# A change to a kernel

A Trainium2 kernel in raw Bass. Each change is traced through the code before it is run; then its result is given, and at the end why.

## The inputs

From the reference program:

~~~python
D_MODEL = 1024
BATCH = 1
SEQ = 1024
DEPTH = 1
GRID_W = 64
CTX_LEN = 256
D_MIX = D_MODEL
D_MLSTM = D_MIX // 2
D_CONV = D_MIX - D_MLSTM
M_HEADS = 4
V_DIM = D_MLSTM // M_HEADS
QK_DIM = V_DIM // 2
D_QK = M_HEADS * QK_DIM
N_GATES = 4 * M_HEADS
CHUNK = 128
CONV_WIDTH = 31
N_EXPERTS = 64
TOP_K = 8
D_EXPERT = D_MODEL // 4
D_SHARED = D_EXPERT
ROUTE_SCALE = 2.5
EXPERT_BLOCK = 128
EPS = 1e-6
IN_SPLITS = (D_QK, 2 * D_QK, 2 * D_QK + D_MLSTM, 2 * D_QK + 2 * D_MLSTM,
             2 * D_QK + 2 * D_MLSTM + N_GATES, 2 * D_QK + 2 * D_MLSTM + N_GATES + D_CONV)
D_IN = 2 * D_QK + 2 * D_MLSTM + N_GATES + 2 * D_CONV
CHUNK_2 = 64
LEFT_CHUNKS = 8
BAND = LEFT_CHUNKS + 1
ATTN_HEADS = 8
HEAD_DIM = 64
D_ATTN = ATTN_HEADS * HEAD_DIM
MAX_REL = 256
REL_FUTURE = CHUNK_2 - 1
N_REL = REL_FUTURE + MAX_REL + 1
D_SSM = D_MODEL // 2
SSM_GROUP = 16
SSM_GROUPS = D_SSM // SSM_GROUP
SSM_STATE = 64
STEP_MIN = 0.001
STEP_MAX = 0.1
N_BRANCH = 2
N_GROUPS = 4
TOP_K_2 = 2
def setup_inputs(seed=0):
    out = dict(first_inputs(seed))
    for name, value in second_inputs(seed + 1).items():
        if name != "x":
            out[name + "_2"] = value
    return out
def setup_inputs(seed=0):
    import zlib
    import numpy as np
    out = dict(_drawn_inputs(seed))
    spreads = {}
    factors = {'conv_ln_b': 2.819,
     'mix_norm_gain_2': 3.657,
     'b_gate_2': 8.0,
     'q_gain_2': 8.0,
     'k_gain_2': 5.985,
     'rel_bias_2': 5.44,
     'ssm_lambda_re_2': 64.0,
     'ssm_log_step_2': 18.887,
     'ssm_b_re_2': 31.728,
     'ssm_b_im_2': 24.624,
     'ssm_c_re_2': 28.848,
     'ssm_c_im_2': 24.952,
     'b_glu_2': 23.275,
     'group_bias_2': 46.705,
     'expert_bias_2': 33.413,
     'ssm_lambda_im_2': 6.289,
     'ffn_norm_gain_2': 4.721}
    for name, (base, spread) in spreads.items():
        noise = np.random.default_rng([zlib.crc32(name.encode()), seed]).standard_normal(out[name].shape)
        drawn = base * np.exp(spread * noise) if base else spread * noise
        out[name] = jnp.asarray(drawn.astype(out[name].dtype))
    for name, factor in factors.items():
        out[name] = (out[name] * factor).astype(out[name].dtype)
    return out
~~~

## The kernel

This version passes the check below. Parts that the changes do not touch are left out, as marked.

~~~python
import math
from contextlib import ExitStack
import concourse.bass as bass
from concourse import mybir
F32 = mybir.dt.float32
F32R = mybir.dt.float32r
I32 = mybir.dt.int32
ACT = mybir.ActivationFunctionType
ALU = mybir.AluOpType
AX_X = mybir.AxisListType.X
P = 128
D = 1024
KD = D // P
T = 1024
# ... lines 15 to 37 left out
        self.sem, self.n = nc.alloc_semaphore(name), 0
    def then(self, ins):
        self.n += 1
        return ins.then_inc(self.sem, 1)
# ... lines 42 to 51 left out
    sb = lambda name, shape, dt=F32: nc.alloc_sbuf_tensor(name, shape, dt)
    s.psum = nc.alloc_psum_tensor("psum", [P, 8 * 512], F32)
    s.bank = [s.psum[:, i * 512:(i + 1) * 512] for i in range(8)]
    s.ident = sb("ident", [P, P])
# ... lines 56 to 64 left out
    s.x_at = -(-nc.sbuf_base // 32) * 32
# ... lines 66 to 81 left out
def sem(s, name):
    s.sems.append(s.nc.alloc_semaphore(name))
    return s.sems[-1]
# ... lines 85 to 203 left out
        self.s, self.at, self.slots, self.part, self.gain_row = s, at, slots, part, gain_row
# ... lines 205 to 207 left out
    def load(self, pool):
        A, s = self.s.A, self.s
        src = A["w_ada"][0].rearrange("(h k p) n -> h p k n", p=P, h=2)
        for h in range(2):
            c0 = (2 + 3 * h) * D
            pool.dma_start(s.gpost[:, h, :], A["b_ada"][0:1, c0:c0 + D].to_broadcast([P, D])).then_inc(self.rows_in, 16)
        n_gain = 0
        for q in range(2 * self.TILES):
            j, kh = divmod(q, 2)
            if q >= 2:
                pool.wait_ge(self.ada_used, q - 1)
            c0 = 2 * D + j * 512
            pool.dma_start(self.slots[q % 2], src[kh][:, :, c0:c0 + 512]).then_inc(self.ada_in[q % 2], 16)
            if kh == 0 and (2 + j // 2) % 3 == 2:
                if n_gain:
                    pool.wait_ge(self.finished, n_gain if n_gain < 3 else self.TILES - 1)
                name = ("g_post_mix", "g_post_ffn")[n_gain // 2]
                pool.dma_start(self.gain_row[:, :], A[name][0:1, (j % 2) * 512:(j % 2) * 512 + 512].to_broadcast([P, 512])).then_inc(self.gain_in, 16)
                n_gain += 1
# ... lines 227 to 232 left out
        to = self.part[:, j % 2, :]
# ... lines 234 to 265 left out
def stage_norm(s, name, src, n_tiles, dst, gain, shift, loaded=None, rows_to=None, sums=None, keep=None):
# ... lines 267 to 273 left out
        normed, turned, moved_a, moved_v = (sem(s, f"{name}_{x}") for x in ("normed", "turned", "moved_a", "moved_v"))
# ... lines 275 to 342 left out
        turned, moved_a, moved_v, kept, src_kept, shift_set = (sem(s, f"{name}_{x}") for x in ("turned", "moved_a", "moved_v", "kept", "src_kept", "shift_set"))
        split = lambda x: x.rearrange("p (q k) -> p k q", k=KD)
        whole = lambda x: x.rearrange("p (k q) -> p k q", k=KD)
# ... lines 346 to 427 left out
    for j, before in reversed(list(enumerate((8, 10, 12, 14, 16, 18, 42, 45)))):
# ... lines 429 to 436 left out
    for kind, _, _ in plan:
        count[kind in by_act] += 1
        place.append(count[kind in by_act])
# ... lines 440 to 442 left out
        w_in = A["w_in"][0].rearrange("(k p) n -> p k n", p=P)
# ... lines 444 to 460 left out
                def load(slot, c0, signal, to=0, n=512):
                    for k in range(0, KD, 4):
                        sp.dma_start(ring[:, slot, k:k + 4, to:to + n], w_in[:, k:k + 4, c0:c0 + n]).then_inc(signal, 16)
# ... lines 464 to 676 left out
    sb = lambda name, shape: s.mixer.enter_context(nc.sbuf_tensor(name, shape, F32))
# ... lines 678 to 694 left out
    s.E, s.EM, s.MX, s.EI, s.EN, s.WS, s.EA = (sb(n, [P, STEPS, 2, H1]) for n in ("E", "EM", "MX", "EI", "EN", "WS", "EA"))
    s.M = sb("M", [P, STEPS + 1, 2, H1])
    s.NMT = sb("NMT", [NCOL, P])
def stage_mlstm(s):
# ... lines 699 to 709 left out
    with nc.sbuf_tensor("neg_mask", [P, 2, P], F32) as neg_mask, \
# ... lines 711 to 720 left out
        with nc.Block() as block:
# ... lines 722 to 790 left out
            def _(act):
# ... lines 792 to 800 left out
                for u, (j, d, h) in enumerate(units):
# ... lines 802 to 804 left out
                    if v >= 0:
# ... lines 806 to 808 left out
                        act.activation(inter[:, v % 2, :], s.bank[2 + v % 2][:, 256:256 + W], ACT.Copy,
                                       scale=s.EI[:, j, d, h:h + 1]).then_inc(inter_ready, 1)
# ... lines 811 to 865 left out
def stage_mix(s):
    nc, A = s.nc, s.A
    N = 512
    with nc.sbuf_tensor("sqh", [P, NT, D_V], F32) as sqh, nc.sbuf_tensor("norm_g", [P, D_V], F32) as norm_g, \
# ... lines 870 to 872 left out
        h_ready, turned, moved_v, moved_a = (sem(s, f"x_{x}") for x in ("h_ready", "turned", "moved_v", "moved_a"))
        mean_done, centred, squared, var_done, y_inv, y_root, y_ready = (sem(s, f"x_{x}") for x in ("mean_done", "centred", "squared", "var_done", "y_inv", "y_root", "y_ready"))
# ... lines 875 to 959 left out
class Post:
    def __init__(self, s, name, y, post, stack, loaded=None, x_back=None):
# ... lines 962 to 964 left out
        self.ss = stack.enter_context(s.nc.sbuf_tensor(f"{name}_pss", [P, NT], F32))
        self.summed, self.inverted, self.rooted, self.scaled, self.x_summed = (
            sem(s, f"{name}_p_{x}") for x in ("summed", "inverted", "rooted", "scaled", "x_summed"))
        self.added = [sem(s, f"{name}_p_added_{x}") for x in ("v", "p")]
    def scalar(self, act, t):
        one = self.ss[:, t:t + 1]
# ... lines 971 to 986 left out
    def vector(self, dve, t):
        one = self.ss[:, t:t + 1]
# ... lines 989 to 999 left out
def stage_out(s, name, src_T, src_low, w_src, post, x_src=None, bias_src=None, src_high=None):
    nc = s.nc
    with ExitStack() as stack:
        sb = lambda n, shape: stack.enter_context(nc.sbuf_tensor(f"{name}_{n}", shape, F32))
        with nc.sbuf_tensor(f"{name}_w_low", [P, KD, D], F32) as w_low:
            pass
        w, w_high = sb("w", [P, KD, D]), sb("w_high", [P, KD, D])
# ... lines 1007 to 1012 left out
        w_in = [sem(s, f"{name}_w_in{i}") for i in range(KD // 2)]
# ... lines 1014 to 1017 left out
        R = lambda ap: ap.bitcast(F32R)
# ... lines 1019 to 1022 left out
        with nc.Block() as block:
            @block.sync
            def _(sp):
                src = w_src.rearrange("(k p) n -> p k n", p=P)
# ... lines 1027 to 1076 left out
            def _(dve):
                for k in range(0, KD, 2):
                    src_part(dve, k)
                    dve.wait_ge(w_cut, k // 2 + 1)
                    dve.tensor_tensor(R(w_low[:, k:k + 2, :]), w[:, k:k + 2, :], w_high[:, k:k + 2, :], ALU.subtract).then_inc(w_ready, 1)
# ... lines 1082 to 1085 left out
                for i in range(2 * NT):
                    t, n = divmod(i, 2)
                    dve.wait_ge(done, i + 1)
                    if inline and n == 0 and t >= SLOTS:
                        dve.wait_ge(inline.added[t % 2], (t - SLOTS) // 2 + 1)
                    cols = slice(n * 512, (n + 1) * 512)
                    other = b[:, cols] if bias_src is not None else s.x[:, t, cols]
                    to = y[:, t % SLOTS, cols] if post is not None else s.x[:, t, cols]
# ... lines 1094 to 1097 left out
                    inline.vector(dve, NT - 1)
class Moe:
    def __init__(self, s, name, E, K, F):
        self.name, self.E, self.K, self.F = name, E, K, F
        self.NB = T * K // P + E
        nc = s.nc
# ... lines 1104 to 1129 stand in the diff
    with nc.sbuf_tensor("w_router", [P, KD, E], F32) as w, nc.sbuf_tensor("b_router", [P, E], F32) as b, \
            nc.sbuf_tensor("score", [P, NT, E], F32) as score, nc.sbuf_tensor("biased", [P, NT, E], F32) as biased, \
            nc.sbuf_tensor("rest", [P, NT, E], F32) as rest, nc.sbuf_tensor("top", [P, NT, 8], F32) as top, \
            nc.sbuf_tensor("wsum", [P, NT], F32) as wsum:
        w_in, logits_done, scored = sem(s, "r_w_in"), sem(s, "r_logits_done"), sem(s, "r_scored")
        with nc.Block() as block:
            @block.sync
            def _(sp):
                sp.dma_start(w[:, :, :], A["w_router"][0].rearrange("(p k) e -> p k e", p=P)).then_inc(w_in, 16)
                sp.dma_start(b[:, :], A["b_router"][0:1, :].to_broadcast([P, E])).then_inc(w_in, 16)
                shared.load(sp)
            @block.tensor
            def _(pe):
                pe.wait_ge(w_in, 32)
# ... lines 1144 to 1149 left out
            def _(act):
                act.wait_ge(logits_done, 1)
                act.activation(score[:, :, :], s.bank[0][:, :].rearrange("p (t e) -> p t e", e=E), ACT.Sigmoid).then_inc(scored, 1)
# ... lines 1153 to 1169 left out
def stage_dispatch(s, mo, gate, mask, start, idx_g, idx_s, row_w, side=None):
    nc = s.nc
    E, K, NB, name = mo.E, mo.K, mo.NB, mo.name
    with nc.sbuf_tensor(f"{name}_key", [P, NT, E], F32) as key, nc.sbuf_tensor(f"{name}_blocks", [P, E], F32) as blocks, \
            nc.sbuf_tensor(f"{name}_before", [P, NT + 1, E], F32) as before, nc.sbuf_tensor(f"{name}_ends", [P, E + 1], F32) as ends, \
            nc.sbuf_tensor(f"{name}_base", [P, E], F32) as base, nc.sbuf_tensor(f"{name}_keys", [P, NT, 8], F32) as keys, \
            nc.sbuf_tensor(f"{name}_dest", [P, NT, K], I32) as dest, nc.sbuf_tensor(f"{name}_pair", [P, NT, K, 3], F32) as pair, \
            nc.sbuf_tensor(f"{name}_hit", [P, E], F32) as hit, nc.sbuf_tensor(f"{name}_tok_i", [P, NT], I32) as tok_i, \
            nc.sbuf_tensor(f"{name}_empty_i", [P, P], I32) as empty_i, nc.sbuf_tensor(f"{name}_empty", [P, P, 3], F32) as empty, \
            nc.sbuf_tensor(f"{name}_back", [P, P, 3], F32) as back:
        ranks_done, keys_ready, empty_ready, table_set = (sem(s, f"{name}_{x}") for x in ("ranks_done", "keys_ready", "empty_ready", "table_set"))
        scattered, read_back, turned, iotas = (sem(s, f"{name}_{x}") for x in ("scattered", "read_back", "tab_turned", "iotas"))
        with nc.Block() as block:
            @block.gpsimd
# ... lines 1184 to 1190 stand in the diff
                    for k in range(K):
                        pool.indirect_dma_start(mo.table, bass.IndirectOffsetOnAxis(ap=dest[:, t, k:k + 1], axis=0),
                                                pair[:, t, k, :], None, bounds_check=NB * P - 1).then_inc(scattered, 16)
            @block.sync
            def _(sp):
                sp.wait_ge(empty_ready, 1)
                sp.dma_start(mo.table.rearrange("(b s) c -> b (s c)", s=P),
                             empty[0:NB, :, :].rearrange("b s c -> b (s c)")).then_inc(table_set, 16)
                for e in range(2):
                    mo.load(sp, e, e)
# ... lines 1201 to 1206 left out
            def _(pe):
                pe.matmul(s.bank[0][:, 0:NT * E], s.tri_le[:, :], mask[:, :, :].rearrange("p t e -> p (t e)"), start=True, stop=True)
                pe.matmul(s.bank[1][:, 0:NT * E], s.ones[:, :], mask[:, :, :].rearrange("p t e -> p (t e)"), start=True, stop=True).then_inc(ranks_done, 1)
# ... lines 1210 to 1212 left out
                for c in range(3):
                    last = pe.transpose(s.bank[2][:, c * P:c * P + NB], back[0:NB, :, c], s.ident[0:NB, 0:NB])
                last.then_inc(turned, 1)
            @block.scalar
            def _(act):
                if side:
                    side.scalar(act)
# ... lines 1220 to 1226 stand in the diff
                    for k in range(K):
                        c.then(dve.tensor_copy(pair[:, :, k, col], tok_i[:, :]))
                c.wait(dve)
                dve.tensor_copy(empty[:, :, 1], empty_i[:, :]).then_inc(empty_ready, 1)
                dve.wait_ge(ranks_done, 1)
                c.then(dve.memset(ends[:, 0:1], 0.0))
                c.then(dve.memset(blocks[:, :], 1.0))
                c.then(dve.memset(before[:, 0, :], 0.0))
                c.link(dve, dve.tensor_copy(before[:, 1:NT + 1, :], s.bank[1][:, 0:NT * E].rearrange("p (t e) -> p t e", t=NT)))
                for t in range(2, NT + 1):
                    c.link(dve, dve.tensor_tensor(before[:, t, :], before[:, t, :], before[:, t - 1, :], ALU.add))
# ... lines 1238 to 1246 left out
                for t in range(NT):
# ... lines 1248 to 1252 left out
                    dve.sem_inc(keys_ready, 1)
                    if side and t in side.AFTER:
                        side.multiply(dve, side.AFTER.index(t))
                if side:
                    side.vector(dve)
# ... lines 1258 to 1266 stand in the diff
    E, F, NB, name = mo.E, mo.F, mo.NB, mo.name
    KF = F // P
    R = lambda ap: ap.bitcast(F32R)
    with ExitStack() as stack:
# ... lines 1271 to 1296 stand in the diff
            with eng.Fori(0, E // 4 - 1) as ep:
                end = None
                for b in range(4):
                    end = one(4 * ep + b, b, ep, False, end)
            end = None
            for b in range(4):
                end = one(E - 4 + b, b, E // 4 - 1, b == 3, end)
# ... lines 1304 to 1315 stand in the diff
                    pool.tensor_copy(ig_now[:, :], idx_g[:, bass.ds(g, 1)]).then_inc(ig_set, 1)
                    pool.wait_ge(ig_set, g + 1)
# ... lines 1318 to 1464 stand in the diff
                        cut(e + 1, (b + 1) % 4)
                    lo = first_block(dve, e) if lo is None else lo
                    hi = first_block(dve, e + 1)
# ... lines 1468 to 1478 stand in the diff
    def __init__(self, s, mo, buffers):
        tensor = lambda n, shape: buffers.enter_context(s.nc.sbuf_tensor(n, shape, F32))
        self.s, self.mo = s, mo
        self.ws, self.wsd = tensor("ws", [P, 2, KD, F1]), tensor("wsd", [P, self.KF, D])
        self.silu, self.hid, self.y = tensor("sh_silu", [P, 2, 512]), tensor("sh_hid", [P, self.KF, T]), tensor("sh_y", [P, self.Y, D])
        self.w_in, self.gu_done, self.silu_ready, self.hid_ready, self.down_done, self.moved = (
            sem(s, f"sh_{x}") for x in ("w_in", "gu_done", "silu_ready", "hid_ready", "down_done", "moved"))
        self.stored = [sem(s, f"sh_stored{i}") for i in range(self.Y)]
    def load(self, sp):
        A = self.s.A
        for i, n in enumerate(("ws_gate", "ws_up")):
            src = A[n][0].rearrange("(p k) f -> p k f", p=P)
            sp.dma_start(self.ws[:, i, :, :], src).then_inc(self.w_in, 16)
        sp.dma_start(self.wsd[:, :, :], A["ws_down"][0].rearrange("(k p) d -> p k d", p=P)).then_inc(self.w_in, 16)
    def store(self, sp):
        for t in range(NT):
            sp.wait_ge(self.moved, 2 * (t + 1))
            sp.dma_start(self.mo.acc[t * P:(t + 1) * P, :], self.y[:, t % self.Y, :]).then_inc(self.stored[t % self.Y], 16)
        for slot in range(self.Y):
            sp.wait_ge(self.stored[slot], 16 * NT // self.Y)
    def tensor(self, pe):
        s, KF = self.s, self.KF
        pe.wait_ge(self.w_in, 48)
# ... lines 1502 to 1510 left out
        for i in range(2 * NT):
# ... lines 1512 to 1519 left out
            last.then_inc(self.down_done, 1)
    def scalar(self, act):
        for i in range(2 * self.KF):
            act.wait_ge(self.gu_done, 2 * i + 1)
# ... lines 1524 to 1526 left out
    def multiply(self, dve, i):
        n, f = divmod(i, self.KF)
        dve.wait_ge(self.gu_done, 2 * i + 2)
# ... lines 1530 to 1532 left out
    def vector(self, dve):
        for i in range(2 * NT):
            t, n = divmod(i, 2)
            dve.wait_ge(self.down_done, i + 1)
# ... lines 1537 to 1539 left out
def ffn1(s):
    nc, A = s.nc, s.A
    mo = Moe(s, "moe1", E1, TOP1, F1)
    gain, shift = (lambda k: s.mod[:, 3, k, 0:1]), (lambda k: s.mod[:, 2, k, 0:1])
    x_kept = nc.dram_tensor("x1_kept", (T, D), F32, kind="Internal").ap()
    stage_norm_rows(s, "norm_f", s.hT, gain, shift, mo.rows, x_kept)
# ... lines 1546 to 1553 stand in the diff
            shared = Shared(s, mo, routing)
            stage_route1(s, mo, gate, mask, shared)
            stage_dispatch(s, mo, gate, mask, start, idx_g, idx_s, row_w, shared)
        stage_experts(s, mo, start, idx_g, idx_s, row_w)
    with ExitStack() as stack:
        acc = stack.enter_context(nc.sbuf_tensor("acc_tok", [P, NT, D], F32))
        acc_in = [sem(s, f"acc1_in{t}") for t in range(NT)]
        x_back = [sem(s, f"x1_back{t}") for t in range(NT)]
        post = Post(s, "post_f", acc, 1, stack, x_back=x_back)
        with nc.Block() as block:
            @block.sync
            def _(sp):
                for t in range(NT):
                    sp.dma_start(acc[:, t, :], mo.acc[t * P:(t + 1) * P, :]).then_inc(acc_in[t], 16)
# ... lines 1568 to 1590 left out
N_REL = FUTURE + MAX_REL + 1
REXT = P - 1 + KEYS
GRP, SG, SP_ = 32, 16, 64
GG = GRP // 2
# ... lines 1595 to 1600 left out
class RelativeBias:
    LO = P - 1 - FUTURE
    def __init__(self, s, stack):
        self.s = s
        self.ext = s.nc.dram_tensor("rel_ext", (H2, REXT + 1), F32, kind="Internal")
        self.tile = stack.enter_context(s.nc.sbuf_tensor("bias2", [P, H2, KEYS], F32))
        self.row = stack.enter_context(s.nc.sbuf_tensor("rext", [H2, REXT + 1], F32))
        self.rel_in, self.ext_ready, self.stored, self.loaded = (sem(s, f"b_{x}") for x in ("rel_in", "ext_ready", "stored", "loaded"))
    def load(self, sp):
        sp.dma_start(self.row[:, self.LO:self.LO + N_REL], self.s.A["rel_bias_2"][0]).then_inc(self.rel_in, 16)
    def spread(self, sp):
# ... lines 1612 to 1614 left out
        src = self.ext.ap()
# ... lines 1616 to 1618 left out
    def extend(self, dve):
        row, lo, hi = self.row, self.LO, self.LO + N_REL
# ... lines 1621 to 1627 left out
class SsmParameters:
    LRE, LIM, STEP, MAG, ANG, SH, CH, AR, AI, FR, FI, T0, T1, T2, M8, NR = range(16)
    def __init__(self, s, stack):
        self.s = s
        sb = lambda name, shape: stack.enter_context(s.nc.sbuf_tensor(name, shape, F32))
# ... lines 1633 to 1660 left out
    def load(self, sp):
        A = self.s.A
        sp.dma_start(self.lam[:, 0, :], A["ssm_lambda_re_2"][0].rearrange("(g two) p -> g (two p)", two=2)).then_inc(self.ins, 16)
        sp.dma_start(self.lam[:, 1, :], A["ssm_lambda_im_2"][0].rearrange("(g two) p -> g (two p)", two=2)).then_inc(self.ins, 16)
        sp.dma_start(self.step2[:, :], A["ssm_log_step_2"][0].rearrange("(g two) -> g two", two=2)).then_inc(self.ins, 16)
        for r, n in enumerate(("ssm_b_re_2", "ssm_b_im_2")):
            sp.dma_start(self.B[:, r, :, :], A[n][0].rearrange("(g two) p c -> (two p) g c", two=2)).then_inc(self.b_in, 16)
        for r, n in enumerate(("ssm_c_re_2", "ssm_c_im_2")):
            src = A[n][0].rearrange("(g two) c p -> g c two p", two=2)
            for g in range(GG):
                q = (g % 8) * SG
                sp.dma_start(self.X[q:q + SG, 2 * r + g // 8, :].rearrange("c (two p) -> c two p", two=2), src[g]).then_inc(self.c_in, 16)
# ... lines 1673 to 1714 left out
        for part in TWO_PI:
# ... lines 1716 to 1752 left out
        for _ in range(3):
# ... lines 1754 to 1760 left out
def stage_qkv(s, qT, kT, v_tok, q_tok, k_tok, bias, ssm):
# ... lines 1762 to 1764 left out
    with nc.sbuf_tensor("w2_ring", [P, 2, KD, 512], F32) as ring, nc.sbuf_tensor("qk_ss", [P, 2, NT * H2], F32) as ss:
        w_ready = [sem(s, f"a_w{i}") for i in range(3)]
        done, copied_v, copied_a, squared, inverted, rooted = (sem(s, f"a_{x}") for x in ("done", "copied_v", "copied_a", "squared", "inverted", "rooted"))
        normed, turned, moved_v, moved_a = (sem(s, f"a_{x}") for x in ("normed", "turned", "moved_v", "moved_a"))
# ... lines 1769 to 1870 left out
        scored, biased, maxed, exped, turned, moved, attended, taken = (sem(s, f"t_{x}") for x in ("scored", "biased", "maxed", "exped", "turned", "moved", "attended", "taken"))
# ... lines 1872 to 1966 left out
        sb = lambda name, shape: ctx.enter_context(nc.sbuf_tensor(name, shape, F32))
# ... lines 1968 to 1983 left out
        sb = lambda name, shape: ctx.enter_context(nc.sbuf_tensor(name, shape, F32))
# ... lines 1985 to 2072 left out
    V, WT, TM, EC, ES, MG, R, SP, dskip = (t[n] for n in ("V", "WT", "TM", "EC", "ES", "MG", "R", "SP", "dskip"))
# ... lines 2074 to 2082 left out
    loc_done, rotated, sp_ready, y_done, y_ready, gelu_ready = (sem(s, f"u_{x}") for x in ("loc_done", "rotated", "sp_ready", "y_done", "y_ready", "gelu_ready"))
# ... lines 2084 to 2204 left out
def ssm2(s, parameters):
    nc = s.nc
    yT = s.x[:, 4:8, :]
    with ExitStack() as ctx:
        sb = lambda name, shape: ctx.enter_context(nc.sbuf_tensor(name, shape, F32))
# ... lines 2210 to 2216 left out
        t["R"] = sb("ssm_R", [P, 2, GG, NCH])
        t["rot"] = sb("ssm_rot", [P, 512])
        stage_ssm(s, t, yT)
def stage_branches(s, yaT, ysT, mT):
    nc, A = s.nc, s.A
    with nc.sbuf_tensor("h_high", [P, KD, T], F32) as h_high, nc.sbuf_tensor("gw_high", [P, 2, KD, 2, P], F32) as w_high, \
            nc.sbuf_tensor("wb_ring", [P, 2, KD, P], F32) as wb, \
            nc.sbuf_tensor("branch_sig", [P, 2, 2, 512], F32) as sig, nc.sbuf_tensor("branch_tmp", [P, 2, 512], F32) as tmp:
        w, w_low = (x[:, 0:4, :].rearrange("p a n -> p (a n)").rearrange("p (q k b c) -> p q k b c", q=2, k=KD, b=2)
# ... lines 2226 to 2231 left out
        R = lambda ap: ap.bitcast(F32R)
        with nc.Block() as block:
# ... lines 2234 to 2243 left out
            def _(pe):
                for i in range(2 * KD):
# ... lines 2246 to 2258 left out
                    for b in range(2):
                        for k in range(KD):
                            if i == 0 and b == 0:
                                pe.wait_ge(h_low_ready, k + 1)
                            high, low = R(w_high[:, m % 2, k, b, :]), R(w_low[:, m % 2, k, b, :])
# ... lines 2264 to 2269 left out
            def _(act):
                def cut(m):
                    act.wait_ge(w_ready[m % 2], 48 * (m // 2 + 1))
                    if m >= 2:
                        act.wait_ge(merged, 2 * (m - 1))
                    act.activation(R(w_high[:, m % 2]), w[:, m % 2], ACT.Copy).then_inc(w_cut, 1)
# ... lines 2276 to 2310 left out
def stage_route2(s, mo, gate, mask):
    nc, A = s.nc, s.A
    NL = NG2 + E2
    with nc.sbuf_tensor("w_r2", [P, KD, NL], F32) as w, nc.sbuf_tensor("b_r2", [P, NL], F32) as b, \
# ... lines 2315 to 2319 left out
        w_in, logits_done, to_exp, exped = (sem(s, f"q_{x}") for x in ("w_in", "logits_done", "to_exp", "exped"))
        one = lambda x, n: x.rearrange("p (t o) -> p t o", o=1).to_broadcast([P, NT, n])
        with nc.Block() as block:
# ... lines 2323 to 2343 left out
            def _(dve):
# ... lines 2345 to 2375 left out
                dve.sem_inc(to_exp, 1)
# ... lines 2377 to 2382 left out
                L(dve.tensor_tensor(gate[:, :, :], gate[:, :, :], one(sums[:, 0, :], E2), ALU.mult))
def ffn2(s):
    nc, A = s.nc, s.A
    mo = Moe(s, "moe2", E2, TOP2, F2)
    v = VEC["ffn_norm_gain_2"]
    gain = lambda k: s.vec[:, v + k:v + k + 1]
    stage_norm_rows(s, "norm_g", s.hT, gain, None, mo.rows, mo.acc)
    out_stored = sem(s, "out_stored")
# ... lines 2391 to 2398 stand in the diff
            stage_dispatch(s, mo, gate, mask, start, idx_g, idx_s, row_w)
        stage_experts(s, mo, start, idx_g, idx_s, row_w)
    with nc.Block() as block:
        @block.sync
        def _(sp):
            sp.dma_start(s.out[0], mo.acc[0:T, :]).then_inc(out_stored, 16)
            sp.wait_ge(out_stored, 16)
def block2(s):
    nc, A = s.nc, s.A
    x_kept = nc.dram_tensor("x2_kept", (T, D), F32, kind="Internal").ap()
# ... lines 2409 to 2451 left out
~~~

## The check

Each version is built for the chip and then run in the instruction-level simulator with its race detector on. The run must end, and the outputs must be finite and agree with the reference within bounds. A version can fail by a data race, a semaphore race, a deadlock, NaN or inf, wrong values, a read of memory that it has not written, or a refusal by the build. The simulator fills memory that was never written with NaN and refuses most reads of bytes that still belong to an earlier tile.

## Change 1, to the kernel above

~~~diff
--- before.py
+++ after.py
@@ -1104,26 +1104,28 @@
         self.rows = nc.dram_tensor(f"{name}_rows", (T, D), F32, kind="Internal").ap()
         self.acc = nc.dram_tensor(f"{name}_acc", (T + P, D), F32, kind="Internal").ap()
         self.table = nc.dram_tensor(f"{name}_table", (self.NB * P, 3), F32, kind="Internal").ap()
-    N_LOAD, RAW, HIGH = 3, 4, 2
+    RAW, HIGH = 4, 2
     GATE, UP, DOWN = slice(0, 2048), slice(2048, 4096), slice(4096, 6144)
     def hold_weights(self, s, buffers, w_gate, w_up, w_down):
         self.buffers = buffers
-        self.raw, self.low = [], []
-        self.w_in = [sem(s, f"{self.name}_w_in{r}") for r in range(self.RAW)]
+        self.raw_at = -(-s.nc.sbuf_base // 32) * 32
+        self.raw = []
+        self.gu_in = [sem(s, f"{self.name}_gu_in{r}") for r in range(self.RAW)]
+        self.dn_in = [sem(s, f"{self.name}_dn_in{r}") for r in range(self.RAW)]
         self.sources = (w_gate, w_up, w_down)
         for r in range(2):
             self.add_slot(s, r)
     def add_slot(self, s, r):
-        with s.nc.sbuf_tensor(f"{self.name}_low{r}", [P, 6144], F32) as low:
-            pass
-        self.low.append(low)
         self.raw.append(self.buffers.enter_context(s.nc.sbuf_tensor(f"{self.name}_raw{r}", [P, 6144], F32)))
+    def load_gate_up(self, sp, e, r):
+        for part, src in zip((self.GATE, self.UP), self.sources):
+            sp.dma_start(self.raw[r][:, part], src[bass.ds(e, 1), :, :].rearrange("o (p k) f -> p (o k f)", p=P)).then_inc(self.gu_in[r], 16)
+    def load_down(self, sp, e, r):
+        sp.dma_start(self.raw[r][:, self.DOWN].rearrange("p (k d) -> p k d", d=D),
+                     self.sources[2][bass.ds(e, 1), :, :].rearrange("o (k p) d -> p (o k) d", p=P)).then_inc(self.dn_in[r], 16)
     def load(self, sp, e, r):
-        w_gate, w_up, w_down = self.sources
-        for part, src in ((self.GATE, w_gate), (self.UP, w_up)):
-            sp.dma_start(self.raw[r][:, part], src[bass.ds(e, 1), :, :].rearrange("o (p k) f -> p (o k f)", p=P)).then_inc(self.w_in[r], 16)
-        sp.dma_start(self.raw[r][:, self.DOWN].rearrange("p (k d) -> p k d", d=D),
-                     w_down[bass.ds(e, 1), :, :].rearrange("o (k p) d -> p (o k) d", p=P)).then_inc(self.w_in[r], 16)
+        self.load_gate_up(sp, e, r)
+        self.load_down(sp, e, r)
 def stage_route1(s, mo, gate, mask, shared):
     nc, A = s.nc, s.A
     E = mo.E
@@ -1184,7 +1186,8 @@
             def _(pool):
                 pool.iota(tok_i[:, :], pattern=[[P, NT]], base=0, channel_multiplier=1).then_inc(iotas, 1)
                 pool.iota(empty_i[:, :], pattern=[[1, P]], base=T, channel_multiplier=0).then_inc(iotas, 1)
-                pool.iota(idx_s[:, 0:1], pattern=[[0, 1]], base=T, channel_multiplier=1).then_inc(iotas, 1)
+                pool.iota(idx_s[:, 0:2], pattern=[[0, 2]], base=T, channel_multiplier=1).then_inc(iotas, 1)
+                pool.iota(idx_s[:, NB + 2:NB + 3], pattern=[[0, 1]], base=T, channel_multiplier=1).then_inc(iotas, 1)
                 pool.wait_ge(table_set, 16)
                 for t in range(NT):
                     pool.wait_ge(keys_ready, t + 1)
@@ -1220,7 +1223,7 @@
             @block.vector
             def _(dve):
                 c = s.dve_c
-                dve.wait_ge(iotas, 3)
+                dve.wait_ge(iotas, 4)
                 c.then(dve.memset(empty[:, :, 0], float(T)))
                 c.then(dve.memset(empty[:, :, 2], 0.0))
                 for col in range(2):
@@ -1258,9 +1261,9 @@
                 dve.wait_ge(turned, 1)
                 c.then(dve.memset(idx_g[:, NB:NB + 2], T))
                 c.then(dve.tensor_copy(idx_g[:, 0:NB], s.bank[2][:, 0:NB]))
-                c.then(dve.tensor_copy(idx_s[:, 1:NB + 1], s.bank[2][:, P:P + NB]))
-                c.then(dve.memset(row_w[:, 0:1], 0.0))
-                c.then(dve.tensor_copy(row_w[:, 1:NB + 1], s.bank[2][:, 2 * P:2 * P + NB]))
+                c.then(dve.tensor_copy(idx_s[:, 2:NB + 2], s.bank[2][:, P:P + NB]))
+                c.then(dve.memset(row_w[:, 0:2], 0.0))
+                c.then(dve.tensor_copy(row_w[:, 2:NB + 2], s.bank[2][:, 2 * P:2 * P + NB]))
                 c.wait(dve)
 def stage_experts(s, mo, start, idx_g, idx_s, row_w):
     nc = s.nc
@@ -1271,26 +1274,27 @@
         sb = lambda n, shape, dt=F32: stack.enter_context(nc.sbuf_tensor(f"{name}_{n}", shape, dt))
         for r in range(2, mo.RAW):
             mo.add_slot(s, r)
-        raw, low, w_in = mo.raw, mo.low, mo.w_in
-        high = [nc.alloc_sbuf_tensor_at(f"{name}_high{h}", [P, 6144], F32, offset=s.x_at + h * 6144 * 4) for h in range(mo.HIGH)]
-        xg, y_blk = sb("xg", [P, D]), sb("y_blk", [P, D])
+        raw, RAW = mo.raw, mo.RAW
+        low = nc.alloc_sbuf_tensor_at(f"{name}_low", [P, RAW * 6144], F32, offset=mo.raw_at)
+        high = nc.alloc_sbuf_tensor_at(f"{name}_high", [P, mo.HIGH * 4096], F32, offset=s.x_at)
+        high_down = nc.alloc_sbuf_tensor_at(f"{name}_high_down", [P, RAW * 2048], F32, offset=s.x_at + mo.HIGH * 4096 * 4)
+        xg, y_blk = sb("xg", [P, D]), sb("y_blk", [P, 2 * D])
         xg_high, xg_low = sb("xg_high", [P, KD, P]), sb("xg_low", [P, KD, P])
         silu, hid = sb("silu", [P, F]), sb("hid", [P, F])
         hid_high, hid_low = sb("hid_high", [P, KF, P]), sb("hid_low", [P, KF, P])
-        ig_now, is_now = sb("ig_now", [P, 1], I32), sb("is_now", [P, 1], I32)
+        ig_now, is_now = sb("ig_now", [P, 1], I32), [sb(f"is_now{q}", [P, 1], I32) for q in range(2)]
         gathered, turned, xh_ready, xl_ready = (sem(s, f"{name}_{x}") for x in ("gathered", "turned", "xh_ready", "xl_ready"))
         gu_done, silu_ready, hid_ready, hid_turned = (sem(s, f"{name}_{x}") for x in ("gu_done", "silu_ready", "hid_ready", "hid_turned"))
-        hh_ready, hl_ready, down_done, y_ready, added = (sem(s, f"{name}_{x}") for x in ("hh_ready", "hl_ready", "down_done", "y_ready", "added"))
+        hh_ready, hl_ready, down_done, y_ready = (sem(s, f"{name}_{x}") for x in ("hh_ready", "hl_ready", "down_done", "y_ready"))
+        added = [sem(s, f"{name}_added{q}") for q in range(2)]
         w_high, w_low = sem(s, f"{name}_w_high"), sem(s, f"{name}_w_low")
-        ig_set, is_set, blank, y_zero, by_zero = (sem(s, f"{name}_{x}") for x in ("ig_set", "is_set", "blank", "y_zero", "by_zero"))
+        ig_set, is_set, blank, y_zero, banks_zero = (sem(s, f"{name}_{x}") for x in ("ig_set", "is_set", "blank", "y_zero", "banks_zero"))
         ig_seen, y_seen, w_seen = (sem(s, f"{name}_{x}") for x in ("ig_seen", "y_seen", "w_seen"))
         HEAD = 1
         bgu, bh, bx = s.bank[0], s.bank[2], s.bank[4:6]
         by = s.bank[6:8]
         both_y = s.psum[:, 6 * 512:8 * 512]
-        gate_up = lambda t, k: t[:, 0:4096].rearrange("p (u k f) -> p u k f", u=2, k=KD)[:, :, k, :]
-        down = lambda t, f, n: t[:, 4096 + f * D + n * 512:4096 + f * D + (n + 1) * 512]
-        PARTS = (mo.GATE, mo.UP, mo.DOWN)
+        of_k = lambda ap, k: ap.rearrange("p (u k f) -> p u k f", u=2, k=KD)[:, :, k, :]
         def first_block(eng, e):
             return eng.value_load(start[0:1, bass.ds(e, 1)], min_val=0, max_val=NB)
         def experts(eng, one):
@@ -1304,12 +1308,15 @@
         with nc.Block() as block:
             @block.sync
             def _(sp):
-                for e in range(2, mo.RAW):
+                for e in range(2, RAW):
                     mo.load(sp, e, e)
                 with sp.Fori(1, E // 4) as ep:
                     for b in range(4):
-                        sp.wait_ge(down_done, first_block(sp, 4 * ep + b - 3) + HEAD)
-                        mo.load(sp, 4 * ep + b, b)
+                        after = first_block(sp, 4 * ep + b - 3)
+                        sp.wait_ge(gu_done, after + HEAD)
+                        mo.load_gate_up(sp, 4 * ep + b, b)
+                        sp.wait_ge(down_done, after + 1 + HEAD)
+                        mo.load_down(sp, 4 * ep + b, b)
             @block.gpsimd
             def _(pool):
                 def gather(g):
@@ -1318,147 +1325,160 @@
                     pool.sem_inc(ig_seen, 1)
                     pool.indirect_dma_start(xg[:, :], None, mo.rows, bass.IndirectOffsetOnAxis(ap=ig_now[:, 0:1], axis=0),
                                             bounds_check=T - 1, oob_is_err=False).then_inc(gathered, 16)
-                def scatter(g):
-                    pool.wait_ge(added, 16 * (g + 1))
-                    pool.tensor_copy(is_now[:, :], idx_s[:, bass.ds(g, 1)]).then_inc(is_set, 1)
-                    pool.wait_ge(is_set, g + 1)
-                    pool.wait_ge(y_ready, g + 1)
+                def scatter(c, q, before, ready):
+                    pool.wait_ge(added[q], 16 * (before + 1 + q))
+                    pool.tensor_copy(is_now[q][:, :], idx_s[:, bass.ds(c, 1)]).then_inc(is_set, 1)
+                    pool.wait_ge(is_set, c + 1)
+                    pool.wait_ge(y_ready, ready)
                     pool.sem_inc(y_seen, 1)
-                    pool.indirect_dma_start(mo.acc, bass.IndirectOffsetOnAxis(ap=is_now[:, 0:1], axis=0), y_blk[:, :], None,
-                                            compute_op=ALU.add).then_inc(added, 16)
-                def one(g):
-                    scatter(g)
-                    pool.wait_ge(turned, 2 * (g + 2))
-                    pool.wait_ge(gathered, 16 * (g + 2))
-                    gather(g + 2)
-                def expert(e, b, ep, last, lo):
-                    lo = first_block(pool, e) if lo is None else lo
-                    hi = first_block(pool, e + 1)
-                    with pool.Fori(lo, hi) as g:
-                        one(g)
-                    return hi
+                    pool.indirect_dma_start(mo.acc, bass.IndirectOffsetOnAxis(ap=is_now[q][:, 0:1], axis=0), y_blk[:, q * D:(q + 1) * D], None,
+                                            compute_op=ALU.add).then_inc(added[q], 16)
                 pool.memset(xg[:, :], 0.0).then_inc(blank, 1)
-                pool.memset(y_blk[:, :], 0.0).then_inc(y_zero, 1)
+                pool.memset(y_blk[:, 0:D], 0.0).then_inc(y_zero, 1)
                 pool.wait_ge(blank, 1)
                 gather(0)
                 pool.wait_ge(y_zero, 1)
-                pool.dma_start(mo.acc[T:T + P, :], y_blk[:, :]).then_inc(added, 16)
+                pool.dma_start(mo.acc[T:T + P, :], y_blk[:, 0:D]).then_inc(added[0], 16)
+                pool.sem_inc(added[1], 32)
                 pool.wait_ge(turned, 2)
                 pool.wait_ge(gathered, 16)
                 gather(1)
-                experts(pool, expert)
                 end = first_block(pool, E)
-                scatter(end)
-                pool.wait_ge(gathered, 16 * (end + 2))
-                pool.wait_ge(added, 16 * (end + 2))
+                pairs = end >> 1
+                with pool.Fori(0, pairs) as j:
+                    for q in range(2):
+                        g = 2 * j + q
+                        pool.wait_ge(turned, 2 * (g + 2))
+                        pool.wait_ge(gathered, 16 * (g + 2))
+                        gather(g + 2)
+                        scatter(g, q, j, g + 1)
+                scatter(2 * pairs, 0, pairs, 2 * pairs + 1)
+                scatter(2 * pairs + 1, 1, pairs, 2 * pairs + 2)
+                scatter(2 * pairs + 2, 0, pairs + 1, end + 2)
+                pool.wait_ge(gathered, 32 * (pairs + 1))
+                pool.wait_ge(added[0], 16 * (pairs + 3))
+                pool.wait_ge(added[1], 16 * (pairs + 3))
             @block.tensor
             def _(pe):
-                for counter in (gu_done, down_done):
+                slot_before = pe.alloc_register(f"{name}_slot_before")
+                for counter in (gu_done, down_done, hid_turned):
                     pe.sem_inc(counter, HEAD)
-                def turn(k):
-                    last = pe.transpose(bx[k // 4][:, (k % 4) * P:(k % 4 + 1) * P], xg[:, k * P:(k + 1) * P], s.ident[:, :])
-                    if k % 4 == 3:
-                        last.then_inc(turned, 1)
-                def one(g, r, h, e):
-                    w_hi, w_lo = high[h], low[r]
+                def turn():
+                    for k in range(KD):
+                        last = pe.transpose(bx[k // 4][:, (k % 4) * P:(k % 4 + 1) * P], xg[:, k * P:(k + 1) * P], s.ident[:, :])
+                        if k % 4 == 3:
+                            last.then_inc(turned, 1)
+                def down(g, r):
+                    pe.wait_ge(y_ready, g + 1)
+                    pe.wait_ge(hh_ready, g + 1)
+                    pe.wait_ge(hl_ready, g + 1)
+                    for f in range(KF):
+                        for n in range(2):
+                            w_hi = R(high_down[:, bass.ds(r * 2048 + (f * D + n * 512), 512)])
+                            w_lo = R(low[:, bass.ds(r * 6144 + (4096 + f * D + n * 512), 512)])
+                            pe.matmul(by[n][:, :], R(hid_high[:, f, :]), w_hi, start=(f == 0), stop=False)
+                            pe.matmul(by[n][:, :], R(hid_high[:, f, :]), w_lo, start=False, stop=False)
+                            last = pe.matmul(by[n][:, :], R(hid_low[:, f, :]), w_hi, start=False, stop=(f == KF - 1))
+                    last.then_inc(down_done, 1)
+                def one(g, b):
+                    w_hi, w_lo = high[:, (b % 2) * 4096:(b % 2 + 1) * 4096], low[:, b * 6144:b * 6144 + 4096]
+                    r = pe.snap(slot_before, min_val=0, max_val=RAW - 1)
                     pe.wait_ge(xh_ready, 2 * (g + 1))
                     pe.wait_ge(xl_ready, 2 * (g + 1))
                     to = bgu.rearrange("p (u f) -> p u f", u=2)
                     for k in range(KD):
                         x_hi, x_lo = R(xg_high[:, k, :]), R(xg_low[:, k, :])
-                        pe.matmul(to, x_hi, R(gate_up(w_hi, k)), start=(k == 0), stop=False)
-                        pe.matmul(to, x_hi, R(gate_up(w_lo, k)), start=False, stop=False)
-                        last = pe.matmul(to, x_lo, R(gate_up(w_hi, k)), start=False, stop=(k == KD - 1))
+                        pe.matmul(to, x_hi, R(of_k(w_hi, k)), start=(k == 0), stop=False)
+                        pe.matmul(to, x_hi, R(of_k(w_lo, k)), start=False, stop=False)
+                        last = pe.matmul(to, x_lo, R(of_k(w_hi, k)), start=False, stop=(k == KD - 1))
                     last.then_inc(gu_done, 1)
                     pe.wait_ge(gathered, 16 * (g + 2))
-                    for k in range(6):
-                        turn(k)
+                    turn()
+                    down(g, r)
                     pe.wait_ge(hid_ready, g + 1)
                     for f in range(KF):
                         last = pe.transpose(bh[:, f * P:(f + 1) * P], hid[:, f * P:(f + 1) * P], s.ident[:, :])
                     last.then_inc(hid_turned, 1)
-                    for k in range(6, KD):
-                        turn(k)
-                    pe.wait_ge(y_ready, g + 1)
-                    pe.wait_ge(w_low, 3 * e + 3)
-                    pe.wait_ge(hh_ready, g + 1)
-                    for f in range(KF):
-                        for n in range(2):
-                            pe.matmul(by[n][:, :], R(hid_high[:, f, :]), R(down(w_hi, f, n)), start=(f == 0), stop=False)
-                            pe.matmul(by[n][:, :], R(hid_high[:, f, :]), R(down(w_lo, f, n)), start=False, stop=False)
-                    pe.wait_ge(hl_ready, g + 1)
-                    for f in range(KF):
-                        for n in range(2):
-                            last = pe.matmul(by[n][:, :], R(hid_low[:, f, :]), R(down(w_hi, f, n)), start=False, stop=(f == KF - 1))
-                    last.then_inc(down_done, 1)
+                    pe.reg_mov(slot_before, b)
                 def expert(e, b, ep, last, lo):
                     lo = first_block(pe, e) if lo is None else lo
                     hi = first_block(pe, e + 1)
-                    pe.wait_ge(w_low, 3 * e + 2)
+                    pe.wait_ge(w_low, 3 * e + 3)
                     pe.sem_inc(w_seen, 1)
                     with pe.Fori(lo, hi) as g:
-                        one(g, b, b % mo.HIGH, e)
+                        one(g, b)
                     return hi
+                pe.reg_mov(slot_before, 0)
                 pe.wait_ge(gathered, 16)
-                for k in range(KD):
-                    turn(k)
+                turn()
                 experts(pe, expert)
+                down(first_block(pe, E), (E - 1) % RAW)
             @block.scalar
             def _(act):
-                def cut(e, r, ep, parts):
-                    act.wait_ge(w_in[r], 16 * mo.N_LOAD * (ep + 1))
-                    for part in parts:
-                        act.activation(R(high[r % mo.HIGH][:, part]), raw[r][:, part], ACT.Copy).then_inc(w_high, 1)
+                def cut(e, r, ep):
+                    act.wait_ge(mo.gu_in[r], 32 * (ep + 1))
+                    for part in (mo.GATE, mo.UP):
+                        at = (r % 2) * 4096 + part.start
+                        act.activation(R(high[:, at:at + 2048]), raw[r][:, part], ACT.Copy).then_inc(w_high, 1)
+                    act.wait_ge(mo.dn_in[r], 16 * (ep + 1))
+                    act.activation(R(high_down[:, r * 2048:(r + 1) * 2048]), raw[r][:, mo.DOWN], ACT.Copy).then_inc(w_high, 1)
                 def take(g, i):
                     act.wait_ge(turned, 2 * g + i + 1)
                     act.activation(R(xg_high[:, 4 * i:4 * i + 4, :]), bx[i].rearrange("p (k n) -> p k n", k=4), ACT.Copy).then_inc(xh_ready, 1)
                 def weigh(g):
                     act.wait_ge(down_done, g + HEAD)
-                    act.wait_ge(added, 16 * (g + 1))
-                    act.activation(y_blk[:, :], both_y, ACT.Copy, scale=row_w[:, bass.ds(g, 1)]).then_inc(y_ready, 1)
+                    act.wait_ge(added[0], 16 * ((g >> 1) + 1))
+                    act.wait_ge(added[1], 16 * (((g + 1) >> 1) + 1))
+                    act.activation(y_blk[:, bass.ds((g & 1) * D, D)], both_y, ACT.Copy, scale=row_w[:, bass.ds(g, 1)]).then_inc(y_ready, 1)
+                def take_hidden(g):
+                    act.wait_ge(hid_turned, g + HEAD)
+                    act.activation(R(hid_high[:, :, :]), bh[:, 0:F].rearrange("p (k n) -> p k n", k=KF), ACT.Copy).then_inc(hh_ready, 1)
                 def one(g):
                     weigh(g)
+                    take_hidden(g)
                     act.wait_ge(gu_done, g + 1 + HEAD)
                     act.activation(silu[:, :], bgu[:, 0:F], ACT.Silu).then_inc(silu_ready, 1)
                     take(g + 1, 0)
-                    act.wait_ge(hid_turned, g + 1)
-                    act.activation(R(hid_high[:, :, :]), bh[:, 0:F].rearrange("p (k n) -> p k n", k=KF), ACT.Copy).then_inc(hh_ready, 1)
                     take(g + 1, 1)
                 def expert(e, b, ep, last, lo):
-                    r, er = (b + 1) % 4, ep + (b == 3)
                     if not last:
-                        cut(e + 1, r, er, PARTS[0:2])
+                        cut(e + 1, (b + 1) % 4, ep + (b == 3))
                     lo = first_block(act, e) if lo is None else lo
-                    if not last:
-                        act.wait_ge(down_done, lo + HEAD)
-                        cut(e + 1, r, er, PARTS[2:3])
                     hi = first_block(act, e + 1)
                     with act.Fori(lo, hi) as g:
                         one(g)
                     return hi
                 s.act_c.link(act, act.activation(silu[:, 0:P], s.ident[:, :], ACT.Silu))
-                cut(0, 0, 0, PARTS)
+                cut(0, 0, 0)
                 take(0, 0)
                 take(0, 1)
-                act.wait_ge(by_zero, 1)
+                act.wait_ge(banks_zero, 2)
+                act.wait_ge(y_zero, 1)
                 experts(act, expert)
-                weigh(first_block(act, E))
+                end = first_block(act, E)
+                weigh(end)
+                take_hidden(end)
+                weigh(end + 1)
             @block.vector
             def _(dve):
                 def cut(e, r):
-                    for i, part in enumerate(PARTS):
+                    for i, part in enumerate((mo.GATE, mo.UP, mo.DOWN)):
+                        at = r * 6144 + part.start
+                        hi = high_down[:, r * 2048:(r + 1) * 2048] if i == 2 else high[:, (r % 2) * 4096 + part.start:(r % 2) * 4096 + part.stop]
                         dve.wait_ge(w_high, 3 * e + i + 1)
-                        dve.tensor_tensor(R(low[r][:, part]), raw[r][:, part], high[r % mo.HIGH][:, part], ALU.subtract).then_inc(w_low, 1)
+                        dve.tensor_tensor(R(low[:, at:at + 2048]), raw[r][:, part], hi, ALU.subtract).then_inc(w_low, 1)
                 def take(g, i):
                     dve.wait_ge(xh_ready, 2 * g + i + 1)
                     k = slice(4 * i, 4 * i + 4)
                     dve.tensor_tensor(R(xg_low[:, k, :]), bx[i].rearrange("p (k n) -> p k n", k=4), xg_high[:, k, :], ALU.subtract).then_inc(xl_ready, 1)
+                def take_hidden(g):
+                    dve.wait_ge(hh_ready, g + 1)
+                    dve.tensor_tensor(R(hid_low[:, :, :]), bh[:, 0:F].rearrange("p (k n) -> p k n", k=KF), hid_high[:, :, :], ALU.subtract).then_inc(hl_ready, 1)
                 def one(g):
+                    take_hidden(g)
                     dve.wait_ge(silu_ready, g + 1)
                     dve.tensor_tensor(hid[:, :], bgu[:, F:2 * F], silu[:, :], ALU.mult).then_inc(hid_ready, 1)
                     take(g + 1, 0)
-                    dve.wait_ge(hh_ready, g + 1)
-                    dve.tensor_tensor(R(hid_low[:, :, :]), bh[:, 0:F].rearrange("p (k n) -> p k n", k=KF), hid_high[:, :, :], ALU.subtract).then_inc(hl_ready, 1)
                     take(g + 1, 1)
                 def expert(e, b, ep, last, lo):
                     if not last:
@@ -1468,11 +1488,13 @@
                     with dve.Fori(lo, hi) as g:
                         one(g)
                     return hi
-                dve.memset(both_y, 0.0).then_inc(by_zero, 1)
+                dve.memset(both_y, 0.0).then_inc(banks_zero, 1)
+                dve.memset(bh, 0.0).then_inc(banks_zero, 1)
                 cut(0, 0)
                 take(0, 0)
                 take(0, 1)
                 experts(dve, expert)
+                take_hidden(first_block(dve, E))
 class Shared:
     KF, Y = F1 // P, 4
     AFTER = (2, 4, 5, 6)
@@ -1546,8 +1568,8 @@
     with ExitStack() as tables:
         tab = lambda name, shape, dt: tables.enter_context(nc.sbuf_tensor(name, shape, dt))
         start = tab("start1", [P, mo.E + 1], I32)
-        idx_g, idx_s = tab("idx_g1", [P, mo.NB + 2], I32), tab("idx_s1", [P, mo.NB + 1], I32)
-        row_w = tab("row_w1", [P, mo.NB + 1], F32)
+        idx_g, idx_s = tab("idx_g1", [P, mo.NB + 2], I32), tab("idx_s1", [P, mo.NB + 3], I32)
+        row_w = tab("row_w1", [P, mo.NB + 2], F32)
         mo.hold_weights(s, tables, A["we_gate"][0], A["we_up"][0], A["we_down"][0])
         with ExitStack() as routing:
             gate, mask = (routing.enter_context(nc.sbuf_tensor(n, [P, NT, mo.E], F32)) for n in ("gate1", "mask1"))
@@ -2391,8 +2413,8 @@
     with ExitStack() as tables:
         tab = lambda name, shape, dt: tables.enter_context(nc.sbuf_tensor(name, shape, dt))
         start = tab("start2", [P, mo.E + 1], I32)
-        idx_g, idx_s = tab("idx_g2", [P, mo.NB + 2], I32), tab("idx_s2", [P, mo.NB + 1], I32)
-        row_w = tab("row_w2", [P, mo.NB + 1], F32)
+        idx_g, idx_s = tab("idx_g2", [P, mo.NB + 2], I32), tab("idx_s2", [P, mo.NB + 3], I32)
+        row_w = tab("row_w2", [P, mo.NB + 2], F32)
         mo.hold_weights(s, tables, A["w_e_gate_2"][0], A["w_e_up_2"][0], A["w_e_down_2"][0])
         with nc.sbuf_tensor("gate2", [P, NT, mo.E], F32) as gate, nc.sbuf_tensor("mask2", [P, NT, mo.E], F32) as mask:
             stage_route2(s, mo, gate, mask)
~~~

### Trace

1. Hunks in order.
- `Moe`: drops `N_LOAD`, the per-slot `low{r}` and `w_in`; adds `raw_at`, `gu_in[r]`, `dn_in[r]`; splits `load`.
- Dispatch, Pool: iotas fill `idx_s[:, 0:2]` and column `NB + 2`; four increments of `iotas`.
- Dispatch, DVE: waits for `iotas` at 4; `idx_s` and `row_w` tables shift to column 2.
- `stage_experts` buffers: one `low` of `RAW * 6144` floats at `raw_at`; `high` 2×4096; `high_down` 4×2048; `y_blk` 2·D; `is_now[q]`, `added[q]`, `banks_zero`.
- SP: loads split on `gu_done` and `down_done`.
- Pool: loop over pairs of blocks, three tail scatters.
- PE: `down` delayed one block, slot from register `slot_before`; `hid_turned` gets `HEAD`.
- ACT and DVE: `cut` rewritten, `take_hidden` added, `bh` zeroed.
- `ffn1`, `ffn2`: `idx_s` `NB + 3`, `row_w` `NB + 2` columns.

2. Dispatch tables. Columns 0, 1 and `NB + 2` of `idx_s` come from iota, 2..NB+1 from the copy; all `NB + 3` are written. `row_w` 0..NB+1 is written; the last read, `weigh(end + 1)`, has end ≤ NB. Four iotas meet `wait_ge(iotas, 4)`. `high` plus `high_down` is 8192 + 8192 floats = 64 KiB at `x_at`, against 48 KiB before; the extent of `s.x` is in lines left out.

3. Does `low` lie over the four raw slots? Before, `add_slot` opened `low{r}` in a `with ... pass` and then allocated `raw{r}`, so each low took the address of its own raw, wherever that was. Now `low` is 98,304 contiguous bytes from `raw_at`, which assumes raw r starts at `raw_at + r * 24576`. `hold_weights` allocates raw0 and raw1 into `tables`. The `routing` stack (and `gate2`, `mask2`) closes before `stage_experts`. There `for r in range(2, mo.RAW): mo.add_slot(s, r)` comes before any `sb(...)` call. With the stack unwound, raw2 and raw3 follow raw1. The start: `raw_at` rounds `sbuf_base` up to 32, a formula also used for `s.x_at`. With E = 64, K = 8, NB = 128, the tables are 260, 520, 524 and 520 bytes, not multiples of 32, so the match depends on allocator alignment, which is not printed. No fault is shown by the printed lines.

4. Meaning of the counters. PE `one(g)` runs gate/up of block g, `turn` of block g+1, `down(g, r)` for block g−1, then the hidden transposes of block g. `down_done` = 1 + number of `down` calls; `down(g)` done gives g + 2. `weigh(g)` waits `down_done ≥ g + 1`, so `down(g−1)`, which is block g−2; it scales by `row_w[:, g]`, which holds block g−2. Columns 0 and 1 carry weight 0. The offsets agree.

5. First trips. `weigh(0)` reads `both_y` after `banks_zero ≥ 2`. It waits `added[0] ≥ 16` (zero DMA out of `y_blk[:, 0:D]`) and `added[1] ≥ 16` (met by the 32). `take_hidden(0)` waits `hid_turned ≥ 1` and reads the zeroed `bh`. `down(0, 0)` waits `y_ready`, `hh_ready`, `hl_ready` ≥ 1 and multiplies zeros by slot 0, written since `w_low ≥ 3`. `weigh(1)` reads that, finite, times 0. PE writes `bh` after `down(0)`'s `hl_ready` wait, so both engines have read it. DVE reads `bh` only after `hh_ready`, which keeps ACT and DVE apart on bank 2.

6. `added` counts. Scatter c = 0 waits `added[0] ≥ 16` and raises it to 32. Scatter c = 1 waits `added[1] ≥ 32` and raises it to 48. `weigh(2)` writes slot 0 and waits `added[0] ≥ 32`: scatter 0 landed. `weigh(3)` writes slot 1 and waits `added[1] ≥ 16 * (2 + 1) = 48`: scatter 1 landed. `weigh(2)` waits `added[1] ≥ 32`, and `weigh(3)` `added[0] ≥ 32`. Slot reuse is closed.

7. Are consecutive accumulating scatters into `mo.acc` ordered? Before, `pool.wait_ge(added, 16 * (g + 1))` made each scatter wait for the preceding one. Now scatter c waits only on `added[q]`, which is scatter c−2. The other path is `y_ready ≥ c + 1`, set by `weigh(c)`. For c = 1: `weigh(1)` needs `added[0] ≥ 16`, the zero DMA, not scatter 0 (32). For c = 2: `weigh(2)` needs `added[1] ≥ 32`, the preset value, not scatter 1 (48). For c = 5: `added[0] ≥ 48` is scatter 2, not scatter 4 (64). So no wait joins scatter c−1 to scatter c.

8. Do they share bytes? Columns 0 and 1 of `idx_s` are both `base=T, channel_multiplier=1`, so scatters 0 and 1 both add into `acc` rows 1024..1151. Later, padding slots take `empty_i`, values T + slot, so neighbouring partly filled blocks share trash rows. The last block of expert e and the first of e+1 can also hold the same token, each token going to 8 experts. The Trainium skill, "DMA: Bandwidth & Descriptors", states that an accumulating DMA reads its destination and writes it later, and that another accumulate landing in between is lost, even from the same ring, unless the earlier DMA's semaphore is awaited. It also states that one queue does not order two DMAs. Scatters 0 and 1 are therefore unordered read-modify-writes of the same DRAM rows on every input.

9. Weights. ACT `cut(e+1)` writes `high` half (e+1)%2, last read by gate/up of expert e−1; ACT's `one(g)` waited `gu_done ≥ g + 2` for those blocks. It writes `high_down` slot (e+1)%4, last read by the delayed `down` of expert e−3's last block L, call L+1. `memset(blocks, 1.0)` suggests at least one block per expert (the following lines are left out), so `weigh(L + 2)` ran in expert e−1 and waited for it. SP: `gu_done ≥ after + 1` covers gate/up through block after−1; `down_done ≥ after + 2` covers `down(after)`, block after−1. `slot_before` is set after each block and read at the top of the next; register-offset operands as matmul inputs rest on builder rules not printed.

10. Tail. For even end = 2p, PE turns blocks 0..2p and the gathers cover 0..2p+1. For odd end = 2p+1, PE needs gather 2p+1, issued at g = 2p−1. `y_ready` finishes at end + 2. Even: scatter 2p+2 waits 2p+2, uses an empty or trash column with `y_blk` slot 0 again. Odd: it waits 2p+3, the real last block. Final `added[0]` = 16 + 16(p+2), `added[1]` = 32 + 16(p+1); both equal `16 * (pairs + 3)`. No deadlock appears: `gather(g + 2)` needs `turned` from PE `one(g)`, which precedes `down(g)`.

11. Weighing. The counts, slots and tail close. The alias of step 3, the 64 KiB overlay and the register offsets rest on unseen lines and could stop the build or trip a memory check. The fault that follows from printed lines is that of steps 7 and 8: adjacent accumulating scatters into `mo.acc` lose their ordering, starting with scatters 0 and 1 on rows T..T+127. The forecast is a data race on DRAM.

Verdict before the run: it fails with a data race (chance of passing: 30 in 100).

### Result

The version failed with a data race.

~~~text
RaceCondition: Single-core race (core 0)
READ(moe1_acc) without proper synchronization with prior op WRITE(moe1_acc) that updates moe1_added0 to 32, but this READ only waited on moe1_added0 >= 16 since its last clear or decrement (1 increments before that are not counted). Both are SDMA packets (numbered per (queue, engine) ring, over the whole run, in the order their producers registered them): prior is packet #90 on SWDGE queue 0 (qPoolDynamic) engine 0; current is packet #92 on SWDGE queue 0 (qPoolDynamic) engine 0: same ring (engine 0), but no packet from #90 up to (not including) #92 carries DMB, and a bit on the later packet it [cut]
Prior Instruction I-6623 :  PL DMACopy out=[dt.float32@moe1_acc_set:[[1024, 1152], [1, 1024]]] in=[dt.float32@moe1_y_blk_set:[[2048, 128], [1, 1024]], dt.int32@moe1_is_now0_set:[[1, 128], [1, 1]], R[Pool_last_index_6621]] queue=qPoolDynamic mode=Copy oob_is_err=True cce_op=AluOpType.add single_packet=False ant_dge_precooked=False  update:S[moe1_added0]+=16
Current Instruction I-6657 :  PL DMACopy out=[dt.float32@moe1_acc_set:[[1024, 1152], [1, 1024]]] in=[dt.float32@moe1_y_blk_set+1024:[[2048, 128], [1, 1024]], dt.int32@moe1_is_now1_set:[[1, 128], [1, 1]], R[Pool_last_index_6655]] queue=qPoolDynamic mode=Copy oob_is_err=True cce_op=AluOpType.add single_packet=False ant_dge_precooked=False  update:S[moe1_added1]+=16
~~~

## Trying a fix

Step 7, with step 8, found this. The message pairs scatter 0 (prior, I-6623, raising `moe1_added0` to 32) with scatter 1 (current, I-6657, from `y_blk+1024`), whose ordering held only `added0 >= 16`; the ring line is cut. `scatter` must also await the other counter at `16 * (before + 2)`.

~~~diff
--- before.py
+++ after.py
@@ -1328,4 +1328,5 @@
                 def scatter(c, q, before, ready):
                     pool.wait_ge(added[q], 16 * (before + 1 + q))
+                    pool.wait_ge(added[1 - q], 16 * (before + 2))
                     pool.tensor_copy(is_now[q][:, :], idx_s[:, bass.ds(c, 1)]).then_inc(is_set, 1)
                     pool.wait_ge(is_set, c + 1)
~~~

Scatter 2j now waits for `added[1]` at 32 + 16j, scatter 2j+1 for `added[0]` at 16 + 16(j + 1): each is the preceding scatter, in the tail too, and both equal `16 * (before + 2)`. The prior scatter is already issued, so no deadlock follows. The two `y_blk` halves stay. What remains is a fault hidden behind this one, in the `low` alias, the overlay at `x_at` or the register-offset operands. Chance of passing: 83 in 100.

The patched version stopped with an error in the simulator.

~~~text
RuntimeError: Attempt to update semaphore #157 moe1_added1 in software dma but it must start at 0 and instead its value is 32
~~~

### A second try, on top of the first

The race report is gone and another fault that it hid now shows, though a stop this early does not prove later scatters clean. The message says that a software DMA updates `moe1_added1`, which must start at 0 but holds 32. That 32 comes from `pool.sem_inc(added[1], 32)`; the first DMA on that semaphore is scatter 1. Change 1 added this line, and no DMA raised `added[1]` before scatter 1. A repair has to supply the same 32 by DMA completions, because every wait on `added[1]` counts from it. The zeroing of `acc` rows T..T+127 can be split by rows: one part raises `added[0]`, two raise `added[1]`, the second after a wait for the first. `weigh(0)` waits only for 16, so ACT must await 32 before it overwrites `y_blk`.

~~~diff
--- before.py
+++ after.py
@@ -1340,6 +1340,8 @@
                 gather(0)
                 pool.wait_ge(y_zero, 1)
-                pool.dma_start(mo.acc[T:T + P, :], y_blk[:, 0:D]).then_inc(added[0], 16)
-                pool.sem_inc(added[1], 32)
+                pool.dma_start(mo.acc[T:T + 64, :], y_blk[0:64, 0:D]).then_inc(added[0], 16)
+                pool.dma_start(mo.acc[T + 64:T + 96, :], y_blk[64:96, 0:D]).then_inc(added[1], 16)
+                pool.wait_ge(added[1], 16)
+                pool.dma_start(mo.acc[T + 96:T + P, :], y_blk[96:P, 0:D]).then_inc(added[1], 16)
                 pool.wait_ge(turned, 2)
                 pool.wait_ge(gathered, 16)
@@ -1456,4 +1458,5 @@
                 act.wait_ge(banks_zero, 2)
                 act.wait_ge(y_zero, 1)
+                act.wait_ge(added[1], 32)
                 experts(act, expert)
                 end = first_block(act, E)
~~~

Only DMAs now raise `added[1]`, from 0 to 32 before scatter 0, so all later counts stand. Scatter 0 awaits `added[0] >= 16` and `added[1] >= 32`, hence all 128 zeroed rows; `weigh(0)` follows every zero read of `y_blk`. The three row ranges are disjoint. The new waits depend only on Pool's opening DMAs, so no cycle arises. Faults further on, in the overlays or the delayed `down`, have not yet been tested to the end. Chance of passing: 80 in 100.

The patched version passed the check.

The run confirms that the race and the refused preset are both gone, in the simulator; the patched version was not run on a chip. The patch cures both faults. In the loop it gives up the overlap of adjacent scatters, which was the fault. `stage_experts` serves both MoE stages, so no second place needs mending. Try 1 placed the hidden fault in the `low` alias, the overlay or the register offsets; it was the preset of `added[1]`. In try 2, "has to supply the same 32" is too strong: waits renumbered for a start at 0 could serve too.

## Why change 1 failed

The Trainium skill, "DMA: Bandwidth & Descriptors", decides it: an accumulating DMA reads its destination and writes it later, one queue does not order two DMAs, and the earlier one's semaphore must be awaited. The starting kernel had `pool.wait_ge(added, 16 * (g + 1))` on a single counter, so each scatter awaited the one before it.

The second fault breaks another rule of that page: a DMA semaphore must be 0 at its first DMA use. Before the change, the zeroing DMA and the scatters alone raised `added`.

The reported pair adds only zero-weighted rows into spare rows 1024..1151. The same gap between adjacent blocks of two experts that share a token can lose a real addend on a chip (not run).

The trace in hindsight. Steps 7 and 8 decided it and named the reported pair.

Steps 5 and 6 count correctly from the preset 32 on `added[1]`, but did not ask whether a semaphore that a DMA raises may be preset. That was the second fault, and the trace did not name it.

Step 9 has one false phrase: "`weigh(L + 2)` ran in expert e−1". It runs there only if expert e−2 has one block; otherwise it runs in e−2. Either way it precedes `cut(e + 1)`.

Steps 2, 3 and 9 rested on left-out lines or unprinted builder rules: the extent of `s.x`, the alignment of `raw_at`, at least one block per expert, register-offset matmul operands. The failing version was built and ran as far as its second scatter, and neither patch touches those lines, so the passing run of the patched version bears them out for the simulator only.

To carry over. When one completion semaphore of accumulating DMAs is split into one per source buffer, check that each accumulate still waits, directly or through a chain of waits, for every earlier one that may touch the same bytes; a per-slot count does not by itself order the accumulates of different slots. Check too that each new semaphore that a software DMA raises is 0 at its first DMA.
